# A change to a kernel

A Trainium2 kernel in raw Bass. Each change is traced through the code before it is run; then its result is given, and at the end why.

## The inputs

From the reference program:

~~~python
D_MODEL = 1024
BATCH = 1
SEQ = 128
DEPTH = 2
DEC_BATCH = 1
DEC_SEQ = 512
PAST_LEN = 128
GRID_W = 64
EPS = 1e-6
ROPE_BASE = 10000.0
Q_BLOCK = 128
N_BRANCH = 4
BRANCH_W = D_MODEL // 4
NA_HEADS = 4
NA_HEAD_DIM = 64
NA_KH = 8
NA_KW = 16
MLA_HEADS = 4
MLA_NOPE = 64
MLA_ROPE = 32
MLA_V = 64
MLA_Q_RANK = 384
MLA_KV_RANK = 256
DF_HEADS = 4
DF_HD = 32
DF_V = 64
SSM_HEADS = 4
SSM_P = 64
SSM_GROUPS = 2
SSM_N = 64
SSM_CONV = 3
SSM_CHUNK = 128
SSM_CONV_DIM = SSM_HEADS * SSM_P + 2 * SSM_GROUPS * SSM_N
N_EXPERTS = 16
EXPERT_FF = 1024
CAP_FACTOR = 2
IN_WIDTHS = (NA_HEADS * NA_HEAD_DIM, NA_HEADS * NA_HEAD_DIM, NA_HEADS * NA_HEAD_DIM,
             MLA_Q_RANK, MLA_KV_RANK, MLA_ROPE,
             DF_HEADS * 2 * DF_HD, DF_HEADS * 2 * DF_HD, DF_HEADS * DF_V,
             SSM_HEADS * SSM_P, SSM_HEADS * SSM_P, SSM_GROUPS * SSM_N, SSM_GROUPS * SSM_N, 2 * SSM_HEADS,
             N_BRANCH * D_MODEL)
IN_WIDTH = sum(IN_WIDTHS)
~~~

The reference program's inputs, by name, type and shape:

~~~text
x_prompt: float32 [1, 128, 1024]
x_sample: float32 [1, 512, 1024]
cache_na_k: float32 [1, 2, 128, 4, 64]
cache_na_v: float32 [1, 2, 128, 4, 64]
cache_mla_ckv: float32 [1, 2, 128, 256]
cache_mla_krope: float32 [1, 2, 128, 32]
cache_df_k: float32 [1, 2, 128, 4, 2, 32]
cache_df_v: float32 [1, 2, 128, 4, 64]
state_ssm: float32 [1, 2, 2, 4, 64, 64]
c: float32 [1, 1024]
c_ctx: float32 [1024]
mod_w: float32 [2, 1024, 6144]
mod_b: float32 [2, 6144]
norm1_g: float32 [2, 1024]
norm2_g: float32 [2, 1024]
w_in: float32 [2, 1024, 7080]
na_rel_bias: float32 [2, 4, 15, 31]
mla_q_norm_g: float32 [2, 384]
mla_kv_norm_g: float32 [2, 256]
mla_w_uq: float32 [2, 384, 384]
mla_w_ukv: float32 [2, 256, 512]
df_lambda: float32 [2, 4, 32]
df_subln_g: float32 [2, 64]
ssm_conv_w: float32 [2, 3, 512]
ssm_conv_b: float32 [2, 512]
ssm_dt_bias: float32 [2, 2, 4]
ssm_a_log: float32 [2, 2, 4]
ssm_d: float32 [2, 4]
ssm_norm_g: float32 [2, 256]
w_branch: float32 [2, 4, 256, 1024]
w_out: float32 [2, 1024, 1024]
router_w: float32 [2, 1024, 16]
exp_w_gate: float32 [2, 16, 1024, 1024]
exp_w_up: float32 [2, 16, 1024, 1024]
exp_w_down: float32 [2, 16, 1024, 1024]
final_norm_g: float32 [1024]
~~~

## The kernel

This version passes the check below. Parts that the changes do not touch are left out, as marked.

~~~python
import math
from contextlib import ExitStack, contextmanager
import numpy as np
# ... lines 4 to 9 stand in the diff
P = 128
D = 1024
KD = D // P
SAMPLE, PROMPT, CTX = 512, 128, 128
T = SAMPLE + PROMPT
NT = T // P
KEYS = SAMPLE + CTX + PROMPT
OWN_P = SAMPLE + CTX
# ... lines 18 to 22 left out
NE = 16
FF = 1024
CAP_S, CAP_P = 2 * SAMPLE // NE, 2 * PROMPT // NE
SLOTS = CAP_S + CAP_P
# ... lines 27 to 33 left out
GROUPS = ((0, 0, SAMPLE), (1, SAMPLE, T))
class Count:
    def __init__(self, sem):
        self.sem, self.n = sem, 0
    def mark(self, ins):
        self.n += 1
        ins.then_inc(self.sem, 1)
        return self.n
    def link(self, eng, ins):
        self.mark(ins)
        eng.wait_ge(self.sem, self.n)
class Load:
    def __init__(self, sem):
        self.sem, self.n = sem, 0
    def start(self, eng, out, in_):
        self.n += 1
        eng.dma_start(out, in_).then_inc(self.sem, 16)
# ... lines 51 to 54 left out
def stage(nc):
    with ExitStack() as own:
        sems = []
        def sem(name):
            s = own.enter_context(nc.semaphore(name))
            sems.append(s.num)
            return s
        def sb(name, shape, dt=F32):
            return own.enter_context(nc.sbuf_tensor(name, shape, dt))
        block = ExitStack()
        b = block.enter_context(nc.Block())
        yield b, sem, sb
        block.close()
        nc.all_engine_barrier(sems_to_clear=range(min(sems), max(sems) + 1))
def layer_row(ap, layer):
    names = " ".join(f"d{i}" for i in range(len(ap.shape) - 1))
    first, rest = ("d0", names.split(" ", 1)[1] if " " in names else "")
    return ap[bass.ds(layer, 1)].rearrange(f"l {names} -> (l {first}) {rest}".strip())
def chunk_columns(vec):
    return vec.rearrange("(c p) -> p c", p=P)
# ... lines 75 to 82 stand in the diff
V_END = V_LI + 2
FEATURE_CHUNKS = 20
M_V = FEATURE_CHUNKS * P
M_DT = M_V + 512
M_END = M_DT + 8
K_NA, K_DF, K_CKV, K_KR, K_N = 0, 2, 4, 6, 7
SXW = T + 4
SX_S, SX_P = 1, SAMPLE + 3
def pcol(t):
    return t * P if t < NT - 1 else SAMPLE + 2
def build(nc, io):
    with ExitStack() as whole:
        def sb(name, shape, dt=F32):
            return whole.enter_context(nc.sbuf_tensor(name, shape, dt))
        g = {}
        g["ps"] = whole.enter_context(nc.psum_tensor("ps", [P, 8, 512], F32))
        g["cst"] = sb("cst", [P, C_END])
        g["x"] = sb("x", [P, KD, T])
        g["h"] = sb("h", [P, KD, T])
        g["vec"] = sb("vec", [P, V_END])
        g["cond"] = sb("cond", [P, KD, 2])
        g["mod"] = sb("mod", [P, 48, 2])
        g["gs1"] = sb("gs1", [P, KD, 2])
        g["gs2"] = sb("gs2", [P, KD, 2])
        g["fin"] = sb("fin", [P, KD])
        begin(nc, io, g)
        with nc.Fori(0, DEPTH) as layer:
            modulation(nc, io, g, layer)
            norm(nc, g, "n1", g["gs1"], g["mod"][:, 0:8, :])
            with ExitStack() as mix:
                def mb(name, shape, dt=F32):
                    g[name] = mix.enter_context(nc.sbuf_tensor(name, shape, dt))
                mb("br", [P, 4, 2, T])
                with ExitStack() as heads:
                    def hb(name, shape, dt=F32):
                        g[name] = heads.enter_context(nc.sbuf_tensor(name, shape, dt))
# ... lines 119 to 124 left out
                    with ExitStack() as lat:
                        for name, shape in (("cq", [P, 3, T]), ("qn", [P, 2, T]), ("qr", [P, T]),
                                            ("kn", [P, 2, KEYS]), ("mv", [P, 6, 256])):
                            g[name] = lat.enter_context(nc.sbuf_tensor(name, shape, F32))
                        projections(nc, io, g, layer)
                        latent_heads(nc, io, g, layer)
                        attention(nc, io, g, layer)
                    ssm(nc, io, g, layer)
# ... lines 133 to 142 stand in the diff
        start_loads = Load(sem("start_loads"))
        @block.sync
        def _(sp):
            start_loads.start(sp, g["cst"][:], io["cst"])
            start_loads.start(sp, g["x"][:], io["x"])
            start_loads.start(sp, g["cond"][:], io["cond"])
            start_loads.start(sp, g["fin"][:], io["fin"])
            sp.wait_ge(start_loads.sem, start_loads.total)
def modulation(nc, io, g, layer):
    ps, vec, mod, cst = g["ps"], g["vec"], g["mod"], g["cst"]
    NCH, RING = 12, 4
    with stage(nc) as (block, sem, sb):
# ... lines 155 to 159 left out
        rows = sb("mod_rows", [2, NCH * 512])
# ... lines 161 to 164 left out
        src = layer_row(io["mod_w"], layer).rearrange("(k p) n -> p k n", p=P)
        @block.sync
        def _(sp):
            sp.dma_start(vec[:], layer_row(io["vec"], layer)).then_inc(vec_loaded, 16)
            for n in range(NCH):
                if n >= RING:
                    sp.wait_ge(chunk_done, n - RING + 1)
                sp.dma_start(w[:, n % RING], src[:, :, n * 512:(n + 1) * 512]).then_inc(w_loaded[n % RING], 16)
        @block.scalar
        def _(act):
            act.activation(e[:], g["cond"][:], ACT.Exp, scale=-1.0).then_inc(exp_done, 1)
        @block.tensor
        def _(pe):
# ... lines 178 to 195 left out
        def _(v):
# ... lines 197 to 200 left out
            for n in range(NCH):
                v.wait_ge(chunk_done, n + 1)
                v.tensor_copy(rows[:, n * 512:(n + 1) * 512], ps[0:2, n % 4, :]).then_inc(rows_done, 1)
# ... lines 204 to 211 left out
def norm(nc, g, name, gain, shift):
    ps, x, h, cst = g["ps"], g["x"], g["h"], g["cst"]
    with stage(nc) as (block, sem, sb):
# ... lines 215 to 222 left out
        def _(act):
# ... lines 224 to 239 left out
        def _(pe):
            for k in range(KD):
                pe.wait_ge(sq_ready, k + 1)
                pe.matmul(ps[:, 0, :], cst[:, C_ONE:C_ONE + P], sq[:, k % 2, 0:SAMPLE], start=(k == 0), stop=(k == KD - 1))
                pe.matmul(ps[:, 1, 0:PROMPT], cst[:, C_ONE:C_ONE + P], sq[:, k % 2, SAMPLE:T],
                          start=(k == 0), stop=(k == KD - 1)).then_inc(sq_used, 1)
        @block.vector
        def _(v):
            v.wait_ge(sq_used, KD)
            v.tensor_scalar(ms[:], ps[:, 0:2].rearrange("p a b -> p (a b)")[:, 0:T], 1.0 / D, EPS, ALU.mult, ALU.add).then_inc(ms_ready, 1)
            v.wait_ge(root_ready, 1)
            v.reciprocal(rstd[:], root[:]).then_inc(rstd_ready, 1)
            v.wait_ge(rstd_ready, 1)
            for k in range(KD):
                if k >= 2:
                    v.wait_ge(h_ready, k - 1)
                if shift is None:
                    v.scalar_tensor_tensor(out=xn[:, k % 2], in0=x[:, k], scalar=gain[:, k:k + 1], in1=rstd[:],
                                           op0=ALU.mult, op1=ALU.mult).then_inc(xn_ready, 1)
                else:
                    v.tensor_tensor(xn[:, k % 2], x[:, k], rstd[:], ALU.mult).then_inc(xn_ready, 1)
def projections(nc, io, g, layer):
    ps, h = g["ps"], g["h"]
# ... lines 263 to 274 left out
    with stage(nc) as (block, sem, sb):
# ... lines 276 to 280 left out
        src = layer_row(io["w_mix"], layer).rearrange("(k p) n -> p k n", p=P)
        ctx = Load(ctx_loaded)
        @block.sync
        def _(sp):
            for n in range(LOADS):
                if n >= RING:
                    sp.wait_ge(chunk_done, 4 * (n - RING + 1))
                sp.dma_start(w[:, n % RING], src[:, :, n * 512:(n + 1) * 512]).then_inc(w_loaded[n % RING], 16)
                if n == 0:
                    ctx.start(sp, kt[:, :, SAMPLE:OWN_P], layer_row(io["ctx_k"], layer))
                    ctx.start(sp, v_sb[:, 4, :], layer_row(io["ctx_v"], layer))
                    sp.dma_start(wdt[:], src[:, :, M_DT:M_END]).then_inc(dt_w_loaded, 16)
            sp.wait_ge(ctx_loaded, ctx.total)
        @block.tensor
        def _(pe):
# ... lines 296 to 321 left out
        def copy_out(eng, odd, copy, done):
            for i in range(FEATURE_CHUNKS + NT):
                if i % 2 != odd:
                    continue
                eng.wait_ge(chunk_done, i + 1)
# ... lines 327 to 337 left out
                last.then_inc(done, 1)
        @block.vector
        def _(v):
            copy_out(v, 0, v.tensor_copy, copied_v)
        @block.scalar
        def _(act):
            copy_out(act, 1, lambda o, i: act.activation(o, i, ACT.Copy), copied_a)
        @block.gpsimd
        def _(pool):
            pool.memset(sx[:, :, 0:1], 0.0)
            pool.memset(sx[:, :, SX_S + SAMPLE:SX_P], 0.0)
            pool.memset(sx[:, :, SXW - 1:SXW], 0.0).then_inc(pads, 1)
def latent_heads(nc, io, g, layer):
    ps, cst, vec, kt, qt, cq = g["ps"], g["cst"], g["vec"], g["kt"], g["qt"], g["cq"]
    qn, qr, kn, mv = g["qn"], g["qr"], g["kn"], g["mv"]
    SPLIT = ((0, SAMPLE, 0), (SAMPLE, T, OWN_P))
    def pair(b, n=T):
        return ps[:, b:b + 2].rearrange("p a b -> p (a b)")[:, 0:n]
    with stage(nc) as (block, sem, sb):
# ... lines 357 to 368 left out
        up_done, up_copied, turned, rotated = (
            sem(n) for n in ("up_done", "up_copied", "turned", "rotated"))
        units = []
        for c in range(3):
            dst = qn[:, c, :] if c < 2 else qr[:]
# ... lines 374 to 385 left out
        def _(sp):
            up.start(sp, wuq[:], layer_row(io["w_uq"], layer).rearrange("(k p) n -> p k n", p=P))
            up.start(sp, wukv[:], layer_row(io["w_ukv"], layer).rearrange("(k p) n -> p k n", p=P))
            sp.wait_ge(normed.sem, 1 + 3 + 4)
            sp.dma_start(layer_row(io["new_k"], layer), kt[:, :, OWN_P:KEYS]).then_inc(out_done, 16)
            sp.dma_start(layer_row(io["new_v"], layer), g["v"][:, 5, :]).then_inc(out_done, 16)
            sp.wait_ge(out_done, 32)
        @block.scalar
        def _(act):
            for c in range(3):
                act.activation(sq[:, c, :], cq[:, c, :], ACT.Square)
            for c in range(2):
                for a, z, ka in SPLIT:
                    last = act.activation(sq[:, 3 + c, a:z], kt[:, K_CKV + c, ka:ka + z - a], ACT.Square)
            last.then_inc(sq_ready, 1)
            act.wait_ge(ms_ready, 2)
            act.activation(root[:], ms[:], ACT.Sqrt).then_inc(root_ready, 1)
            for i in range(NU):
                act.wait_ge(up_done, i + 1)
                for dst, a, z in units[i][0]:
                    act.activation(dst, pair(2 * (i % 3), z), ACT.Copy).then_inc(up_copied, 1)
        @block.tensor
        def _(pe):
# ... lines 409 to 432 left out
        def _(v):
# ... lines 434 to 441 left out
            for c in range(2):
                for a, z, ka in SPLIT:
                    dst = kt[:, K_CKV + c, ka:ka + z - a]
# ... lines 445 to 454 left out
def attention(nc, io, g, layer):
    ps, cst, vec, kt, qt, br = g["ps"], g["cst"], g["vec"], g["kt"], g["qt"], g["br"]
    qn, qr, kn, mv, vv = g["qn"], g["qr"], g["kn"], g["mv"], g["v"]
    NA, MLA, DF = range(3)
    units = []
    for branch in (NA, MLA, DF):
        for hd in range(HEADS):
            lo, c = 64 * (hd % 2), hd // 2
            for t in range(NT):
                for comp in range(2 if branch == DF else 1):
# ... lines 465 to 474 left out
                    units.append(dict(branch=branch, hd=hd, t=t, comp=comp, parts=parts, vals=vals,
                                      scale=(64 ** -0.5, 96 ** -0.5, 32 ** -0.5)[branch],
                                      biased=branch == NA and t < NT - 1,
                                      first=comp == 0, last=branch != DF or comp == 1,
# ... lines 479 to 487 left out
    def out_place(u):
        x = units[u]
        lo = 64 * (x["hd"] % 2)
        return (br[lo:lo + 64, x["branch"], x["hd"] // 2, x["t"] * P:(x["t"] + 1) * P],
                ps[lo:lo + 64, 6 + outs[u] % 2, 0:P])
    with stage(nc) as (block, sem, sb):
# ... lines 494 to 516 left out
        chain = Count(sem("attention_vector_chain"))
        @block.sync
        def _(sp):
            sp.dma_start(bias[:], layer_row(io["bias"], layer)).then_inc(bias_loaded, 16)
        @block.tensor
        def _(pe):
            def score(u):
# ... lines 524 to 527 left out
                for a in range(k0, k1, 512):
                    z = min(a + 512, k1)
                    dst = scores(u, z - k0)[:, a - k0:z - k0]
# ... lines 531 to 593 left out
        def _(v):
# ... lines 595 to 605 left out
            def maximum(u):
# ... lines 607 to 612 left out
                if x["biased"]:
# ... lines 614 to 617 left out
                    chain.link(v, v.tensor_scalar(biased[:, u % 2, SAMPLE:n], src[:, SAMPLE:n], x["scale"], None, ALU.mult))
                    src = biased[:, u % 2, 0:n]
# ... lines 620 to 632 left out
            def copy_out(u):
                if units[u]["last"]:
                    v.wait_ge(out_done, u + 1)
                    dst, src = out_place(u)
# ... lines 637 to 651 left out
def ssm(nc, io, g, layer):
    ps, cst, vec, sx, sz, br = g["ps"], g["cst"], g["vec"], g["sx"], g["sz"], g["br"]
# ... lines 654 to 656 left out
    with stage(nc) as (block, sem, sb):
# ... lines 658 to 672 left out
        wd = sb("w_dif", [P, 4])
# ... lines 674 to 685 left out
        chain = Count(sem("ssm_vector_chain"))
# ... lines 687 to 689 left out
        def _(sp):
            sp.dma_start(state[:, 0], layer_row(io["state"], layer)).then_inc(state_loaded, 16)
            sp.wait_ge(y_added, 2 * NS)
            sp.dma_start(layer_row(io["new_state"], layer), state[:, 1]).then_inc(state_out, 16)
            sp.wait_ge(state_out, 16)
        @block.scalar
        def _(act):
# ... lines 697 to 721 left out
        def _(pe):
# ... lines 723 to 734 left out
            for t in range(NT):
                if t >= 1:
                    pe.wait_ge(bc_read, t)
                for gr in range(2):
                    lo = 64 * gr
# ... lines 740 to 743 left out
            for s, (dr, t) in enumerate(steps):
# ... lines 745 to 750 left out
                for hd in range(4):
                    lo, gl = 64 * (hd % 2), 64 * (hd // 2)
                    dst = ps[lo:lo + 64, 5 + 2 * (hd // 2), 0:P]
# ... lines 754 to 763 left out
        def _(v):
# ... lines 765 to 768 left out
            for c in range(4):
# ... lines 770 to 772 left out
                ins = v.scalar_tensor_tensor(out=xc[:, c], in0=sx[:, c, 2:2 + CW], scalar=w[2], in1=xc[:, c], op0=ALU.mult, op1=ALU.add)
# ... lines 774 to 778 left out
            v.tensor_scalar(dte[:], dte[:], 1.0, None, ALU.add).then_inc(dt_one, 1)
# ... lines 780 to 810 left out
            for s, (dr, t) in enumerate(steps):
# ... lines 812 to 814 left out
                v.tensor_copy(arep[:], a8[:, t, heads].unsqueeze(2).broadcast_to([P, 4, P])).then_inc(rep_ready, 1)
                v.wait_ge(dec_ready, 2 * s + 1)
                v.tensor_tensor(wd[:], along[:, :, lc], nac[:, t, heads], ALU.add).then_inc(wd_ready, 1)
# ... lines 818 to 824 left out
                for gr in range(2):
                    lo = 64 * gr
# ... lines 827 to 829 left out
                v.tensor_tensor(mm[:].rearrange("p (a b) c -> p a b c", a=2), dec[:].rearrange("p (a b) c -> p a b c", a=2),
                                gm[:, t, dr].unsqueeze(2).broadcast_to([P, 2, 2, P]), ALU.mult).then_inc(mix_ready, 1)
                v.wait_ge(y_done, s + 1)
                yt = y[:, :, t * P:(t + 1) * P]
                v.tensor_tensor(yt, yt, ps[:, 5:8:2, 0:P], ALU.add).then_inc(y_added, 1)
                for gr in range(2):
                    lo = 64 * gr
                    for m in range(2):
                        hd = 2 * gr + m
                        st = state[lo:lo + 64, t // 4, dr, m, :]
                        ins = v.scalar_tensor_tensor(out=st, in0=st, scalar=e0[lo:lo + 64, hd, lc:lc + 1],
# ... lines 841 to 848 left out
            v.tensor_scalar(yms[:], ps[:, 0:2].rearrange("p a b -> p (a b)")[:, 0:T], 1.0 / 256, EPS, ALU.mult, ALU.add).then_inc(yms_ready, 1)
# ... lines 850 to 854 left out
def merge(nc, io, g, layer):
    ps, x, h, br, mod = g["ps"], g["x"], g["h"], g["br"], g["mod"]
# ... lines 857 to 860 left out
    def pair(b):
        return ps[:, b:b + 2].rearrange("p a b -> p (a b)")[:, 0:T]
    with stage(nc) as (block, sem, sb):
        w = sb("merge_w", [P, RING, KD, 512])
        wb = sb("merge_wb", [P, 2, 2, D])
        eg = sb("gate_exp", [P, 2, T])
# ... lines 867 to 870 left out
        gate_done, proj_done, exp_done, gated, out_done, x_added = (
            sem("merge_" + n) for n in ("gate_done", "proj_done", "exp_done", "gated", "out_done", "x_added"))
        chain = Count(sem("merge_vector_chain"))
# ... lines 874 to 877 left out
        def _(sp):
            for i in range(10):
                if i >= RING:
                    sp.wait_ge(proj_done, 4 * (i - RING + 1))
                src = w_gate[:, :, i * 512:(i + 1) * 512] if i < 8 else w_out[:, :, (i - 8) * 512:(i - 7) * 512]
                sp.dma_start(w[:, i % RING], src).then_inc(w_loaded[i % RING], 16)
                if i < 8 and i % 2 == 0:
                    n = i // 2
                    if n >= 2:
                        sp.wait_ge(proj_done, 8 * (n - 1))
                    sp.dma_start(wb[:, n % 2], w_branch[n]).then_inc(wb_loaded[n % 2], 16)
        @block.tensor
        def _(pe):
            for u, (n, d) in enumerate(units):
# ... lines 892 to 902 left out
                last.then_inc(gate_done, 1)
# ... lines 904 to 912 left out
            for d in range(KD):
# ... lines 914 to 916 left out
                if d >= 4:
                    pe.wait_ge(x_added, d - 3)
# ... lines 919 to 924 left out
        def _(act):
            for u in range(NU):
                act.wait_ge(gate_done, u + 1)
                if u >= 2:
                    act.wait_ge(gated, u - 1)
                act.activation(eg[:, u % 2], pair(2 * (u % 2)), ACT.Exp, scale=-1.0).then_inc(exp_done, 1)
        @block.vector
        def _(v):
            for u, (n, d) in enumerate(units):
# ... lines 934 to 937 left out
                dst = mix[:, d] if n == 0 else prod[:, u % 2]
                v.tensor_tensor(dst, pair(4 + 2 * (u % 2)), eg[:, u % 2], ALU.mult).then_inc(gated, 1)
# ... lines 940 to 943 left out
            for d in range(KD):
# ... lines 945 to 948 left out
                last.then_inc(x_added, 1)
def router(nc, io, g, layer):
    ps, cst, h, htok, pos, aff = g["ps"], g["cst"], g["h"], g["htok"], g["pos"], g["aff"]
    with stage(nc) as (block, sem, sb):
# ... lines 953 to 963 left out
        rw_loaded, logits_done, tok_turned, tok_copied, arg_ready, exp_done, aff_ready, aff_turned, slot_ready, slot_turned = (
            sem("router_" + n) for n in ("w_loaded", "logits_done", "tok_turned", "tok_copied", "arg_ready", "exp_done",
                                         "aff_ready", "aff_turned", "slot_ready", "slot_turned"))
        chain = Count(sem("router_vector_chain"))
        @block.sync
        def _(sp):
            sp.dma_start(rw[:], layer_row(io["router_w"], layer).rearrange("(k p) n -> p k n", p=P)).then_inc(rw_loaded, 16)
        @block.tensor
        def _(pe):
# ... lines 973 to 978 left out
            for t in range(NT):
# ... lines 980 to 984 left out
                last.then_inc(tok_turned, 1)
# ... lines 986 to 994 left out
        def _(act):
            act.wait_ge(arg_ready, 1)
            act.activation(e[:], e[:], ACT.Exp).then_inc(exp_done, 1)
            for t in range(NT):
                act.wait_ge(tok_turned, t + 1)
                act.activation(htok[:, t, :], ps[:, 2 * (t % 2):2 * (t % 2) + 2].rearrange("p a b -> p (a b)"),
                               ACT.Copy).then_inc(tok_copied, 1)
        @block.vector
# ... lines 1003 to 1010 stand in the diff
            v.tensor_tensor(e[:], logits, mx[:].unsqueeze(2).broadcast_to([P, NT, NE]), ALU.subtract).then_inc(arg_ready, 1)
            v.wait_ge(exp_done, 1)
            link(v.tensor_reduce(su[:], e[:], AXX, ALU.add))
            link(v.reciprocal(rc[:], su[:]))
            v.tensor_tensor(aff[:, :, 0:NE], e[:], rc[:].unsqueeze(2).broadcast_to([P, NT, NE]), ALU.mult).then_inc(aff_ready, 1)
            v.wait_ge(aff_turned, 1)
            link(v.tensor_copy(left[:], ps[0:NE, 4:6].rearrange("p a b -> p (a b)")[:, 0:T]))
# ... lines 1018 to 1025 left out
            v.tensor_scalar(slot[:], slot[:], -1.0, None, ALU.add).then_inc(slot_ready, 1)
            v.wait_ge(slot_turned, 1)
            chain.mark(v.tensor_copy(pos[:, :, 0:NE], ps[:, 7, 0:NT * NE].rearrange("p (a b) -> p a b", a=NT)))
class LoopCount:
    def __init__(self, sem, i, per, base=0):
        self.sem, self.i, self.per, self.base, self.n = sem, i, per, base, 0
    def mark(self, ins):
        self.n += 1
        ins.then_inc(self.sem, 1)
# ... lines 1035 to 1177 stand in the diff
        y_out = sem("y_out")
        @block.sync
        def _(sp):
            sp.dma_start(io["y"], g["h"][:]).then_inc(y_out, 16)
            sp.wait_ge(y_out, 16)
def constants():
    c = np.zeros((P, C_END), np.float32)
    i, j = np.arange(P)[:, None], np.arange(P)[None, :]
# ... lines 1186 to 1193 left out
    start = np.clip(col - 8, 0, GRID_W - 16)
    c[:, C_WIN:C_WIN + GRID_W] = np.where((kc >= start) & (kc < start + 16), 0.0, -1e30)
    quarter = ROPE // 4
    inv = (10000.0 ** (-np.arange(quarter, dtype=np.float32) / quarter)).astype(np.float32)
    f = (np.arange(P) % ROPE) // 2
    tok = np.arange(SAMPLE)
    at = np.where(f[:, None] < quarter, (tok // GRID_W)[None, :], (tok % GRID_W)[None, :]).astype(np.float32)
# ... lines 1201 to 1206 stand in the diff
    def feat(x, chunks):
        return x.reshape(x.shape[0], chunks, P).transpose(2, 1, 0)
    def cols(x):
        return x.reshape(L, -1, P).transpose(0, 2, 1)
    def everywhere(x):
        x = x.reshape(L, 1, -1)
        return np.broadcast_to(x, (L, P, x.shape[2]))
# ... lines 1214 to 1219 left out
    o["vec"] = np.concatenate([
        cols(a["mod_b"]), cols(a["norm1_g"]), cols(a["norm2_g"]), cols(a["mla_q_norm_g"]), cols(a["mla_kv_norm_g"]),
        np.tile(a["df_subln_g"], (1, 2))[:, :, None], cw, cols(a["ssm_conv_b"]), everywhere(a["ssm_dt_bias"]),
# ... lines 1223 to 1234 left out
    rows = []
# ... lines 1236 to 1253 left out
def collect(r):
# ... lines 1255 to 1260 left out
    return (y[None, SAMPLE:], y[None, :SAMPLE], keys(K_NA, 2).reshape(1, L, PROMPT, HEADS, 64),
            nv[:, :, :256].reshape(1, L, PROMPT, HEADS, 64), keys(K_CKV, 2), keys(K_KR, 1)[..., :ROPE],
            keys(K_DF, 2).reshape(1, L, PROMPT, HEADS, 2, 32), nv[:, :, 256:].reshape(1, L, PROMPT, HEADS, 64), state)
def kernel(**inputs):
    import concourse.bacc as bacc
    from concourse.bass_utils import run_bass_kernel_spmd
    arrays = lay_out({n: np.asarray(v) for n, v in inputs.items()})
    nc = bacc.Bacc("TRN2", target_bir_lowering=False, num_devices=1)
# ... lines 1269 to 1274 stand in the diff
~~~

## The check

Each version is built for the chip and then run in the instruction-level simulator with its race detector on. The run must end, and the outputs must be finite and agree with the reference within bounds. A version can fail by a data race, a semaphore race, a deadlock, NaN or inf, wrong values, a read of memory that it has not written, or a refusal by the build. The simulator fills memory that was never written with NaN and refuses most reads of bytes that still belong to an earlier tile.

## Change 1, to the kernel above

~~~diff
--- before.py
+++ after.py
@@ -4,6 +4,7 @@
 import concourse.bass as bass
 from concourse import mybir
 F32 = mybir.dt.float32
+F32R = mybir.dt.float32r
 ALU = mybir.AluOpType
 ACT = mybir.ActivationFunctionType
 AXX = mybir.AxisListType.X
@@ -75,8 +76,8 @@
 C_ID, C_LE, C_GE, C_ROT, C_BLK, C_ONE, C_SLOT, C_WIN = 0, 128, 256, 384, 512, 640, 768, 768 + SLOTS
 C_COS = C_WIN + GRID_W
 C_SIN = C_COS + SAMPLE
-C_LAM = C_SIN + SAMPLE
-C_END = C_LAM + 1
+C_TOK = C_SIN + SAMPLE
+C_END = C_TOK + NT
 V_MODB, V_N1, V_N2, V_QG, V_KVG, V_SUB, V_CW, V_CB, V_DTB, V_ALOG, V_SD, V_SG, V_LAM = (
     0, 48, 56, 64, 67, 69, 70, 82, 86, 94, 102, 104, 106)
 V_LI = V_LAM + 128
@@ -133,10 +134,15 @@
                 merge(nc, io, g, layer)
             norm(nc, g, "n2", g["gs2"], g["mod"][:, 24:32, :])
             with ExitStack() as moe:
-                for name, shape in (("htok", [P, NT, D]), ("pos", [P, NT, NE + 1]), ("aff", [P, NT, NE + 1])):
-                    g[name] = moe.enter_context(nc.sbuf_tensor(name, shape, F32))
-                router(nc, io, g, layer)
+                for name, shape, dt in (("rows", [SLOTS, NE], mybir.dt.uint32), ("weight", [SLOTS, NE], F32)):
+                    g[name] = moe.enter_context(nc.sbuf_tensor(name, shape, dt))
+                with ExitStack() as route:
+                    for name, shape in (("htok", [P, NT, D]), ("pos", [P, NT, NE]), ("aff", [P, NT, NE])):
+                        g[name] = route.enter_context(nc.sbuf_tensor(name, shape, F32))
+                    router(nc, io, g, layer)
+                    choose(nc, io, g)
                 experts(nc, io, g, layer)
+            add_experts(nc, io, g)
         finish(nc, io, g)
 def begin(nc, io, g):
     with stage(nc) as (block, sem, sb):
@@ -1003,8 +1009,6 @@
         def _(v):
             link = lambda ins: chain.link(v, ins)
             logits = ps[:, 6, 0:NT * NE].rearrange("p (a b) -> p a b", a=NT)
-            chain.mark(v.memset(pos[:, :, NE:NE + 1], -1.0))
-            chain.mark(v.memset(aff[:, :, NE:NE + 1], 0.0))
             chain.mark(v.memset(ones[:], 1.0))
             v.wait_ge(logits_done, 1)
             link(v.tensor_reduce(mx[:], logits, AXX, ALU.max))
@@ -1035,143 +1039,247 @@
     def link(self, eng, ins):
         self.mark(ins)
         eng.wait_ge(self.sem, self.i * self.per + (self.base + self.n))
-def experts(nc, io, g, layer):
-    ps, cst, x, acc, htok, pos, aff, mod = (g[n] for n in ("ps", "cst", "x", "h", "htok", "pos", "aff", "mod"))
-    def pair(b, rows, n):
-        return ps[0:rows, b:b + 2].rearrange("p a b -> p (a b)")[:, 0:n]
+def choose(nc, io, g):
+    ps, cst, htok, pos, aff = g["ps"], g["cst"], g["htok"], g["pos"], g["aff"]
+    rows, weight = g["rows"], g["weight"]
     with stage(nc) as (block, sem, sb):
-        wg = sb("exp_wg", [P, KD, FF])
-        wu = sb("exp_wu", [P, KD, FF])
-        wd = sb("exp_wd", [P, KD, D])
-        pc = sb("pos_col", [P, NT])
-        fc = sb("aff_col", [P, NT])
-        pick = sb("pick", [P, NT, SLOTS])
-        give = sb("give", [P, NT, SLOTS])
-        give_t = sb("give_turned", [SLOTS, T])
-        xe = sb("xe", [SLOTS, D])
-        xet = sb("xe_turned", [P, KD, SLOTS])
-        hid = sb("hid", [SLOTS, FF])
-        hidt = sb("hid_turned", [P, KD, SLOTS])
-        ye = sb("ye", [SLOTS, D])
-        wg_loaded, wu_loaded, wd_loaded = sem("wg_loaded"), sem("wu_loaded"), sem("wd_loaded")
-        (picks_ready, gathered, gives_turned, xe_copied, give_copied, xe_turned, xet_copied, gate_done, up_done, gate_exp,
-         hid_ready, hid_turned, hidt_copied, down_done, ye_copied, chunk_scattered, chunk_added) = (
-            sem("exp_" + n) for n in (
-                "picks_ready", "gathered", "gives_turned", "xe_copied", "give_copied", "xe_turned", "xet_copied", "gate_done",
-                "up_done", "gate_exp", "hid_ready", "hid_turned", "hidt_copied", "down_done", "ye_copied", "chunk_scattered",
-                "chunk_added"))
-        chain_sem = sem("exp_vector_chain")
-        def expert_w(name, e):
-            a = io[name][bass.ds(layer, 1), bass.ds(e, 1)] if not isinstance(e, int) else io[name][bass.ds(layer, 1), e:e + 1]
-            return a.rearrange("l e (k p) n -> p (l e k) n", p=P)
+        info = sb("tok_info", [P, NT, NE, 2])
+        pick = sb("pick", [P, 2, NT, SLOTS])
+        zero = sb("zero_rows", [P, D])
+        zero_ready, info_ready, pick_ready, picked, slots_done, rows_out = (
+            sem("choose_" + n) for n in ("zero_ready", "info_ready", "pick_ready", "picked", "slots_done", "rows_out"))
+        @block.gpsimd
+        def _(pool):
+            pool.memset(zero[:], 0.0).then_inc(zero_ready, 1)
         @block.sync
         def _(sp):
-            def load(e, first):
-                for buf, name, used, loaded in ((wg, "exp_w_gate", gate_done, wg_loaded), (wu, "exp_w_up", up_done, wu_loaded),
-                                                (wd, "exp_w_down", down_done, wd_loaded)):
-                    if not first:
-                        sp.wait_ge(used, e)
-                    sp.dma_start(buf[:], expert_w(name, e)).then_inc(loaded, 16)
-            load(0, True)
-            with sp.Fori(1, NE) as e:
-                load(e, False)
+            sp.dma_start(io["tok_rows"].rearrange("(t p) d -> p t d", p=P), htok[:]).then_inc(rows_out, 16)
+            sp.wait_ge(zero_ready, 1)
+            for t in range(NT):
+                sp.dma_start(io["sum_rows"][t * P:(t + 1) * P, :], zero[:]).then_inc(rows_out, 16)
+            sp.wait_ge(rows_out, 16 * (NT + 1))
+        @block.vector
+        def _(v):
+            v.tensor_copy(info[:, :, :, 0], cst[:, C_TOK:C_TOK + NT].unsqueeze(2).broadcast_to([P, NT, NE]))
+            v.tensor_copy(info[:, :, :, 1], aff[:, :, 0:NE]).then_inc(info_ready, 1)
+            for e in range(NE):
+                if e >= 2:
+                    v.wait_ge(picked, e - 1)
+                v.tensor_tensor(pick[:, e % 2], cst[:, C_SLOT:C_SLOT + SLOTS].unsqueeze(1).broadcast_to([P, NT, SLOTS]),
+                                pos[:, :, e:e + 1].broadcast_to([P, NT, SLOTS]), ALU.is_equal).then_inc(pick_ready, 1)
+            v.wait_ge(picked, NE)
+            found = ps[0:SLOTS, 0, 0:2 * NE].rearrange("p (a b) -> p a b", b=2)
+            v.tensor_copy(rows[:], found[:, :, 0])
+            v.tensor_copy(weight[:], found[:, :, 1]).then_inc(slots_done, 1)
         @block.tensor
         def _(pe):
-            with pe.Fori(0, NE) as e:
-                pe.wait_ge(picks_ready, e + 1)
-                for half in range(2):
-                    for t in range(NT):
-                        last = pe.matmul(ps[0:SLOTS, half, :], pick[:, t, :], htok[:, t, half * 512:(half + 1) * 512],
-                                         start=(t == 0), stop=(t == NT - 1))
-                last.then_inc(gathered, 1)
+            pe.wait_ge(info_ready, 1)
+            for e in range(NE):
+                pe.wait_ge(pick_ready, e + 1)
                 for t in range(NT):
-                    last = pe.transpose(ps[0:SLOTS, 2 + t // 4, (t % 4) * P:(t % 4 + 1) * P], give[:, t, :], cst[:, C_ID:C_ID + P])
-                last.then_inc(gives_turned, 1)
-                pe.wait_ge(xe_copied, e + 1)
+                    last = pe.matmul(ps[0:SLOTS, 0, 2 * e:2 * e + 2], pick[:, e % 2, t, :], info[:, t, e, :],
+                                     start=(t == 0), stop=(t == NT - 1))
+                last.then_inc(picked, 1)
+def experts(nc, io, g, layer):
+    ps, cst, rows, weight = (g[n] for n in ("ps", "cst", "rows", "weight"))
+    UNITS, RAW, SPLIT = 6, 4, 2
+    WEIGHTS = ("exp_w_gate", "exp_w_up", "exp_w_down")
+    def pair(b, rows_, n):
+        return ps[0:rows_, b:b + 2].rearrange("p a b -> p (a b)")[:, 0:n]
+    def turned(b):
+        return ps[:, b:b + 2, 0:4 * SLOTS]
+    with stage(nc) as (block, sem, sb):
+        raw = sb("w_raw", [P, RAW, KD, 512])
+        whi = sb("w_hi", [P, SPLIT, KD, 512], F32R)
+        wlo = sb("w_lo", [P, SPLIT, KD, 512], F32R)
+        xe = sb("xe", [SLOTS, 2, D])
+        xhi = sb("xe_hi", [P, KD, SLOTS], F32R)
+        xlo = sb("xe_lo", [P, KD, SLOTS], F32R)
+        hid = sb("hid", [SLOTS, FF])
+        hhi = sb("hid_hi", [P, KD, SLOTS], F32R)
+        hlo = sb("hid_lo", [P, KD, SLOTS], F32R)
+        ye = sb("ye", [SLOTS, 2, D])
+        raw_loaded = [sem(f"raw_loaded{i}") for i in range(RAW)]
+        xe_loaded = [sem(f"xe_loaded{i}") for i in range(2)]
+        (split_free, hi_ready, lo_ready, xe_turned, xhi_ready, xlo_ready, gate_exp, hid_ready,
+         hid_turned, hhi_ready, hlo_ready, ye_free, ye_ready, down_free, rows_added) = (
+            sem("exp_" + n) for n in (
+                "split_free", "hi_ready", "lo_ready", "xe_turned", "xhi_ready", "xlo_ready",
+                "gate_exp", "hid_ready", "hid_turned", "hhi_ready", "hlo_ready", "ye_free", "ye_ready", "down_free",
+                "rows_added"))
+        chain_sem = sem("exp_vector_chain")
+        def each_pair(eng, body):
+            with eng.Fori(0, NE // 2 - 1) as q:
+                for j in range(2):
+                    body(q * 2 + j, q, j, False)
+            for j in range(2):
+                body(NE - 2 + j, NE // 2 - 1, j, j == 1)
+        @block.sync
+        def _(sp):
+            def load(e, j, u):
+                i = UNITS * j + u
+                src = io[WEIGHTS[u // 2]][bass.ds(layer, 1), bass.ds(e, 1)] if not isinstance(e, int) else \
+                    io[WEIGHTS[u // 2]][bass.ds(layer, 1), e:e + 1]
+                half = slice((u % 2) * 512, (u % 2 + 1) * 512)
+                sp.dma_start(raw[:, i % RAW], src.rearrange("l e (k p) n -> p (l e k) n", p=P)[:, :, half]).then_inc(
+                    raw_loaded[i % RAW], 16)
+            def expert(e, q, j, last_one):
+                for u in range(UNITS - RAW if last_one else UNITS):
+                    sp.wait_ge(lo_ready, e * UNITS + (u + 1))
+                    ahead = u + RAW
+                    load(e + ahead // UNITS, (j + ahead // UNITS) % 2, ahead % UNITS)
+            for u in range(RAW):
+                load(0, 0, u)
+            each_pair(sp, expert)
+        @block.gpsimd
+        def _(pool):
+            def gather(e):
+                pool.indirect_dma_start(out=xe[:, e % 2, :], out_offset=None, in_=io["tok_rows"],
+                                        in_offset=bass.IndirectOffsetOnAxis(rows[:, e:e + 1], 0)).then_inc(xe_loaded[e % 2], 16)
+            pool.sem_inc(ye_free, 2)
+            gather(0)
+            gather(1)
+            for e in range(NE):
+                if e + 2 < NE:
+                    pool.wait_ge(xe_turned, e + 1)
+                    gather(e + 2)
+                pool.wait_ge(ye_ready, e + 1)
+                pool.indirect_dma_start(out=io["sum_rows"], out_offset=bass.IndirectOffsetOnAxis(rows[:, e:e + 1], 0),
+                                        in_=ye[:, e % 2, :], in_offset=None, compute_op=ALU.add).then_inc(rows_added, 16)
+                pool.wait_ge(rows_added, 16 * (e + 1))
+                pool.sem_inc(ye_free, 1)
+        @block.tensor
+        def _(pe):
+            def turn_tokens(e, q, j):
+                pe.wait_ge(xe_loaded[j], q * 16 + 16)
                 for k in range(KD):
-                    last = pe.transpose(ps[:, k // 4, (k % 4) * SLOTS:(k % 4 + 1) * SLOTS], xe[:, k * P:(k + 1) * P],
+                    last = pe.transpose(ps[:, 4 + k // 4, (k % 4) * SLOTS:(k % 4 + 1) * SLOTS], xe[:, j, k * P:(k + 1) * P],
                                         cst[0:SLOTS, C_ID:C_ID + SLOTS])
                 last.then_inc(xe_turned, 1)
-                pe.wait_ge(xet_copied, e + 1)
-                for w, loaded, done, b in ((wg, wg_loaded, gate_done, 4), (wu, wu_loaded, up_done, 6)):
-                    pe.wait_ge(loaded, 16 * e + 16)
-                    for half in range(2):
-                        for k in range(KD):
-                            last = pe.matmul(ps[0:SLOTS, b + half, :], xet[:, k, :], w[:, k, half * 512:(half + 1) * 512],
-                                             start=(k == 0), stop=(k == KD - 1))
-                    last.then_inc(done, 1)
+            def unit(e, j, u, bank, hi, lo):
+                s = (UNITS * j + u) % SPLIT
+                pe.wait_ge(lo_ready, e * UNITS + (u + 1))
+                for k in range(KD):
+                    pe.matmul(ps[0:SLOTS, bank, :], hi[:, k, :], whi[:, s, k, :], start=(k == 0), stop=False)
+                    pe.matmul(ps[0:SLOTS, bank, :], hi[:, k, :], wlo[:, s, k, :], start=False, stop=False)
+                    last = pe.matmul(ps[0:SLOTS, bank, :], lo[:, k, :], whi[:, s, k, :], start=False, stop=(k == KD - 1))
+                last.then_inc(split_free, 1)
+            def expert(e, q, j, last_one):
+                pe.wait_ge(xlo_ready, e + 1)
+                for u in range(4):
+                    unit(e, j, u, u, xhi, xlo)
+                if not last_one:
+                    turn_tokens(e + 1, q + 1 if j else q, 1 - j)
                 pe.wait_ge(hid_ready, e + 1)
+                pe.wait_ge(down_free, e + 1)
                 for k in range(KD):
-                    last = pe.transpose(ps[:, k // 4, (k % 4) * SLOTS:(k % 4 + 1) * SLOTS], hid[:, k * P:(k + 1) * P],
+                    last = pe.transpose(ps[:, 6 + k // 4, (k % 4) * SLOTS:(k % 4 + 1) * SLOTS], hid[:, k * P:(k + 1) * P],
                                         cst[0:SLOTS, C_ID:C_ID + SLOTS])
                 last.then_inc(hid_turned, 1)
-                pe.wait_ge(hidt_copied, e + 1)
-                pe.wait_ge(give_copied, e + 1)
-                pe.wait_ge(wd_loaded, 16 * e + 16)
-                for half in range(2):
-                    for k in range(KD):
-                        last = pe.matmul(ps[0:SLOTS, 2 + half, :], hidt[:, k, :], wd[:, k, half * 512:(half + 1) * 512],
-                                         start=(k == 0), stop=(k == KD - 1))
-                last.then_inc(down_done, 1)
-                pe.wait_ge(ye_copied, e + 1)
-                for k in range(KD):
-                    if k >= 2:
-                        pe.wait_ge(chunk_added, e * KD + (k - 1))
-                    b = 4 + 2 * (k % 2)
-                    pe.matmul(ps[:, b, :], ye[:, k * P:(k + 1) * P], give_t[:, 0:SAMPLE], start=True, stop=True)
-                    pe.matmul(ps[:, b + 1, 0:PROMPT], ye[:, k * P:(k + 1) * P], give_t[:, SAMPLE:T],
-                              start=True, stop=True).then_inc(chunk_scattered, 1)
-                pe.wait_ge(chunk_added, e * KD + KD)
+                pe.wait_ge(hlo_ready, e + 1)
+                for u in (4, 5):
+                    unit(e, j, u, 2 + u, hhi, hlo)
+            pe.sem_inc(split_free, SPLIT)
+            turn_tokens(0, 0, 0)
+            each_pair(pe, expert)
         @block.scalar
         def _(act):
-            with act.Fori(0, NE) as e:
-                act.wait_ge(gathered, e + 1)
-                act.activation(xe[:], pair(0, SLOTS, D), ACT.Copy).then_inc(xe_copied, 1)
-                act.wait_ge(gives_turned, e + 1)
-                act.activation(give_t[:], pair(2, SLOTS, T), ACT.Copy).then_inc(give_copied, 1)
-                act.wait_ge(gate_done, e + 1)
-                act.activation(hid[:], pair(4, SLOTS, FF), ACT.Exp, scale=-1.0).then_inc(gate_exp, 1)
-                act.wait_ge(down_done, e + 1)
-                act.activation(ye[:], pair(2, SLOTS, D), ACT.Copy).then_inc(ye_copied, 1)
+            def split_hi(e, q, j, u):
+                if u == UNITS:
+                    e, q, j, u = e + 1, q + j, 1 - j, 0
+                i = UNITS * j + u
+                act.wait_ge(raw_loaded[i % RAW], q * (16 * 2 * UNITS // RAW) + 16 * (i // RAW + 1))
+                act.wait_ge(split_free, e * UNITS + (u + 1))
+                act.activation(whi[:, i % SPLIT], raw[:, i % RAW], ACT.Copy).then_inc(hi_ready, 1)
+            def tokens_hi(e):
+                act.wait_ge(xe_turned, e + 1)
+                act.activation(xhi[:].rearrange("p (a b) c -> p a (b c)", a=2), turned(4), ACT.Copy).then_inc(xhi_ready, 1)
+            def expert(e, q, j, last_one):
+                for u in (1, 2, 3):
+                    split_hi(e, q, j, u)
+                act.wait_ge(split_free, e * UNITS + (SPLIT + 2))
+                act.activation(hid[:], pair(0, SLOTS, FF), ACT.Exp, scale=-1.0).then_inc(gate_exp, 1)
+                split_hi(e, q, j, 4)
+                split_hi(e, q, j, 5)
+                act.wait_ge(hid_turned, e + 1)
+                act.activation(hhi[:].rearrange("p (a b) c -> p a (b c)", a=2), turned(6), ACT.Copy).then_inc(hhi_ready, 1)
+                if not last_one:
+                    tokens_hi(e + 1)
+                    split_hi(e, q, j, UNITS)
+                act.wait_ge(split_free, e * UNITS + (SPLIT + UNITS))
+                act.wait_ge(ye_free, e + 1)
+                act.activation(ye[:, j, :], pair(6, SLOTS, D), ACT.Copy, scale=weight[:, bass.ds(e, 1)] if not isinstance(e, int)
+                               else weight[:, e:e + 1]).then_inc(ye_ready, 1)
+                act.sem_inc(down_free, 1)
+            act.sem_inc(down_free, 1)
+            tokens_hi(0)
+            split_hi(0, 0, 0, 0)
+            each_pair(act, expert)
         @block.vector
         def _(v):
-            def picks(e, chain):
-                if isinstance(e, int):
-                    pcol_, acol = pos[:, :, e:e + 1], aff[:, :, e:e + 1]
-                else:
-                    pcol_, acol = pos[:, :, bass.ds(e, 1)], aff[:, :, bass.ds(e, 1)]
-                chain.mark(v.tensor_copy(pc[:].unsqueeze(2), pcol_))
-                chain.link(v, v.tensor_copy(fc[:].unsqueeze(2), acol))
-                chain.link(v, v.tensor_tensor(pick[:], cst[:, C_SLOT:C_SLOT + SLOTS].unsqueeze(1).broadcast_to([P, NT, SLOTS]),
-                                              pc[:].unsqueeze(2).broadcast_to([P, NT, SLOTS]), ALU.is_equal))
-                v.tensor_tensor(give[:], pick[:], fc[:].unsqueeze(2).broadcast_to([P, NT, SLOTS]), ALU.mult).then_inc(picks_ready, 1)
-            start = LoopCount(chain_sem, 0, 0)
-            start.mark(v.memset(acc[:], 0.0))
-            picks(0, start)
-            with v.Fori(0, NE) as e:
-                chain = LoopCount(chain_sem, e, 6, base=start.n)
-                v.wait_ge(xe_turned, e + 1)
-                v.tensor_copy(xet[:].rearrange("p (a b) c -> p a (b c)", a=2), ps[:, 0:2, 0:4 * SLOTS]).then_inc(xet_copied, 1)
-                v.wait_ge(gives_turned, e + 1)
-                picks(e + 1, chain)
+            def split_lo(e, j, u):
+                if u == UNITS:
+                    e, j, u = e + 1, 1 - j, 0
+                i = UNITS * j + u
+                v.wait_ge(hi_ready, e * UNITS + (u + 1))
+                v.tensor_tensor(wlo[:, i % SPLIT], raw[:, i % RAW], whi[:, i % SPLIT].bitcast(F32), ALU.subtract).then_inc(lo_ready, 1)
+            def tokens_lo(e):
+                v.wait_ge(xhi_ready, e + 1)
+                v.tensor_tensor(xlo[:].rearrange("p (a b) c -> p a (b c)", a=2), turned(4),
+                                xhi[:].bitcast(F32).rearrange("p (a b) c -> p a (b c)", a=2), ALU.subtract).then_inc(xlo_ready, 1)
+            def expert(e, q, j, last_one):
+                chain = LoopCount(chain_sem, e, 3)
+                for u in (1, 2, 3):
+                    split_lo(e, j, u)
                 v.wait_ge(gate_exp, e + 1)
                 chain.link(v, v.tensor_scalar(hid[:], hid[:], 1.0, None, ALU.add))
                 chain.link(v, v.reciprocal(hid[:], hid[:]))
-                chain.link(v, v.tensor_tensor(hid[:], hid[:], pair(4, SLOTS, FF), ALU.mult))
-                v.wait_ge(up_done, e + 1)
-                v.tensor_tensor(hid[:], hid[:], pair(6, SLOTS, FF), ALU.mult).then_inc(hid_ready, 1)
-                v.wait_ge(hid_turned, e + 1)
-                v.tensor_copy(hidt[:].rearrange("p (a b) c -> p a (b c)", a=2), ps[:, 0:2, 0:4 * SLOTS]).then_inc(hidt_copied, 1)
+                chain.link(v, v.tensor_tensor(hid[:], hid[:], pair(0, SLOTS, FF), ALU.mult))
+                split_lo(e, j, 4)
+                v.wait_ge(split_free, e * UNITS + (SPLIT + 4))
+                v.tensor_tensor(hid[:], hid[:], pair(2, SLOTS, FF), ALU.mult).then_inc(hid_ready, 1)
+                v.wait_ge(hhi_ready, e + 1)
+                v.tensor_tensor(hlo[:].rearrange("p (a b) c -> p a (b c)", a=2), turned(6),
+                                hhi[:].bitcast(F32).rearrange("p (a b) c -> p a (b c)", a=2), ALU.subtract).then_inc(hlo_ready, 1)
+                if not last_one:
+                    tokens_lo(e + 1)
+                split_lo(e, j, 5)
+                if not last_one:
+                    split_lo(e, j, UNITS)
+                assert chain.n == chain.per
+            tokens_lo(0)
+            split_lo(0, 0, 0)
+            each_pair(v, expert)
+def add_experts(nc, io, g):
+    ps, cst, x, mod = g["ps"], g["cst"], g["x"], g["mod"]
+    with stage(nc) as (block, sem, sb):
+        tok = sb("sum_tok", [P, NT, D])
+        loaded = [sem(f"sum_loaded{t}") for t in range(NT)]
+        tok_turned, x_added = sem("sum_turned"), sem("sum_added")
+        @block.sync
+        def _(sp):
+            for t in range(NT):
+                sp.dma_start(tok[:, t, :], io["sum_rows"][t * P:(t + 1) * P, :]).then_inc(loaded[t], 16)
+        @block.tensor
+        def _(pe):
+            for t in range(NT):
+                pe.wait_ge(loaded[t], 16)
+                if t >= 4:
+                    pe.wait_ge(x_added, t - 3)
                 for k in range(KD):
-                    v.wait_ge(chunk_scattered, e * KD + (k + 1))
-                    v.tensor_tensor(acc[:, k, :], acc[:, k, :], pair(4 + 2 * (k % 2), P, T), ALU.add).then_inc(chunk_added, 1)
-                assert chain.n == chain.per
-            v.wait_ge(chunk_added, KD * NE)
-            for k in range(KD):
-                for grp, a, z in GROUPS:
-                    last = v.scalar_tensor_tensor(out=x[:, k, a:z], in0=acc[:, k, a:z], scalar=mod[:, 40 + k, grp:grp + 1],
-                                                  in1=x[:, k, a:z], op0=ALU.mult, op1=ALU.add)
-            last.then_inc(chain_sem, 1)
+                    last = pe.transpose(ps[:, 2 * (t % 4) + k // 4, (k % 4) * P:(k % 4 + 1) * P],
+                                        tok[:, t, k * P:(k + 1) * P], cst[:, C_ID:C_ID + P])
+                last.then_inc(tok_turned, 1)
+        @block.vector
+        def _(v):
+            for t in range(NT):
+                grp = int(t == NT - 1)
+                v.wait_ge(tok_turned, t + 1)
+                for k in range(KD):
+                    dst = x[:, k, t * P:(t + 1) * P]
+                    last = v.scalar_tensor_tensor(out=dst, in0=ps[:, 2 * (t % 4) + k // 4, (k % 4) * P:(k % 4 + 1) * P],
+                                                  scalar=mod[:, 40 + k, grp:grp + 1], in1=dst, op0=ALU.mult, op1=ALU.add)
+                last.then_inc(x_added, 1)
 def finish(nc, io, g):
     norm(nc, g, "nf", g["fin"], None)
     with stage(nc) as (block, sem, sb):
@@ -1201,6 +1309,7 @@
     angle = at * inv[f % quarter][:, None]
     c[:, C_COS:C_COS + SAMPLE] = np.cos(angle)
     c[:, C_SIN:C_SIN + SAMPLE] = np.sin(angle)
+    c[:, C_TOK:C_TOK + NT] = np.arange(NT)[None, :] * P + np.arange(P)[:, None]
     return c
 def lay_out(a):
     L = DEPTH
@@ -1269,6 +1378,8 @@
     io = {n: nc.dram_tensor(f"in_{n}", a.shape, mybir.dt.from_np(a.dtype), kind="ExternalInput").ap() for n, a in arrays.items()}
     for n, shape in OUTS.items():
         io[n] = nc.dram_tensor(f"out_{n}", shape, F32, kind="ExternalOutput").ap()
+    for n in ("tok_rows", "sum_rows"):
+        io[n] = nc.dram_tensor(n, (T, D), F32).ap()
     build(nc, io)
     r = run_bass_kernel_spmd(nc, [{f"in_{n}": a for n, a in arrays.items()}], core_ids=[0])
     return tuple(np.ascontiguousarray(v) for v in collect(r.results[0]))
~~~

### Trace

**Step 1. The hunks, in order.**
- `F32R` is added.
- `C_LAM` (one column) becomes `C_TOK` (NT = 5 columns), so `C_END` grows by 4.
- `build`: `rows` [80,16] uint32 and `weight` [80,16] live for the MoE part. `htok`, `pos`, `aff` are freed after `choose`. `add_experts` is called last.
- Router: two memsets of column NE are gone, and pos/aff are NE wide.
- `choose`: `info`, `pick` ring of 2, `zero`, PSUM bank 0, DRAM `tok_rows` and `sum_rows`, six semaphores.
- `experts`: raw ring 4, hi/lo ring 2, gather and scatter-add by Pool, banks 0-7, 22 semaphores.
- `add_experts`: `tok`, all eight banks, five load semaphores plus two.
- `constants` fills `C_TOK`; `kernel` declares two internal DRAM tensors.

**Step 2. Constants and router.** `C_TOK` = 768+80+64+512+512 = 1936 and `C_END` = 1941. Column t holds `t*128 + p`, which matches `"(t p) d -> p t d"`. No printed line still names `C_LAM`; omitted lines cannot be checked. The removed memsets were `chain.mark` calls, and `Count` recomputes its waits from `self.n`, so no constant goes stale. The old reader of column NE was `picks(e + 1, chain)`, which is removed. `choose` reads only `0:NE`, which the router writes.

**Step 3. SBUF space in `experts`.** Persistent bytes: cst 7764, x 20480, h 20480, vec 236*4 = 944, cond 64, mod 384, gs1 64, gs2 64, fin 32, giving 50276. rows and weight add 128, giving 50404. Stage bytes: raw 65536, whi 32768, wlo 32768, xe 8192, xhi 2560, xlo 2560, hid 4096, hhi 2560, hlo 2560, ye 8192, giving 161792. The total is 212196. The Trainium skill's SBUF page gives 224 − 16, about 208 KiB usable. About 600 bytes remain. Rounding cst and vec up to 32 bytes costs 28. It fits, narrowly; builder constants of a few words would still fit.

**Step 4. `choose`.** For e = 0 and 1 no wait is needed. At e = 2 `v.wait_ge(picked, 1)` frees slot 0; at e = 15 it waits for 14, so expert 13 is done with slot 1. Is the bank shared by sixteen `start=True` groups a hazard? Groups run one after another, each closed before the next starts, in disjoint columns 2e:2e+2. `start` clears bits, not data, so finished sums stay. DVE reads after `picked` 16, all 32 columns written. One-hot products give exact integers up to 639 for the uint32 copy. Could rows repeat within an expert? Slots are distinct ranks per expert, 64 plus 16; the lines computing ranks are partly omitted. The DRAM writes end at `rows_out` 16*6 = 96: one `tok_rows` DMA plus five zero DMAs. zero is ready before its reads. `htok` is released only after the stage barrier.

**Step 5. Raw loads.** Let G be the global unit, 12q+i. ACT waits `q*48 + 16*(i//4+1)` on slot i%4. G = 0 needs 16, G = 4 needs 32, G = 12 (q=1, i=0) needs 64, its fourth load of slot 0. G = 95: q=7, i=11, needs 336+48 = 384, the 24th load. SP waits `lo_ready` G+1 before reloading with G+4, so hi and lo have both read. One load per slot is in flight. The last expert loads only ahead = 4, 5. At e = 14 u = 2..5 load expert 15. The total is 96 units.

**Step 6. Split ring.** `pe.sem_inc(split_free, SPLIT)` gives 2. The hi copy of G waits G+1, so units through G−2 have finished and slot G%2 is free. The lo write waits `hi_ready` G+1, inheriting that. For expert 0: gate Exp waits 4 (units 0, 1), hid multiply waits 6 (units 0-3), ye waits 8 (all six). These agree with banks 0,1; 2,3; 6,7.

**Step 7. Deadlock walk.** ACT opens with `tokens_hi(0)`, `split_hi(0)`, and DVE follows. Units 0-3 drain through splits 1-3. Split 4 needs unit 2, split 5 needs unit 3; both lo predecessors are issued before the DVE's blocking waits. Then hid is turned, hhi and hlo are made. PE unit 4 needs lo 5 in count, already done. ACT does `tokens_hi(1)`, then unit 6's hi needs unit 4. DVE does `tokens_lo(1)`, lo 5, lo 6. Unit 5 needs lo 6 in count, which DVE supplies without needing unit 5. ye then runs. At e = 2 ye needs `ye_free` 3, met by the first scatter. Pool's gather 2 waits `xe_turned` 1. No cycle appears. For e = 15 the skips agree on PE, ACT and DVE.

**Step 8. PSUM and buffer reuse.** Tokens for e+1 overwrite banks 4,5 after PE passed `xlo_ready` e+1. `xe_turned` follows units 0-3 in PE order, so xhi and xlo may be rewritten. Banks 0-3 are reused after `hid_ready`. hhi is rewritten after ACT waited for all six units; hid after `hid_turned`.

**Step 9. Is `act.sem_inc(down_free, 1)` too early?** The Trainium skill's PSUM page warns that a sequencer increment can fire while the engine instruction before it runs. So it does not prove ye's read of banks 6,7 ended. PE's next write there also sits behind `pe.wait_ge(hid_ready, e + 1)`. That increment needs `gate_exp` for the new expert, an ACT instruction behind ye in a strict FIFO. That line orders the banks without `down_free`.

**Step 10. Pool DMAs.** Each xe slot has its own semaphore. `turn_tokens` for e+1 uses q or q+1 with slot 1−j: e = 1 (q=0, j=1) turns 2 with wait 32 on slot 0, its second gather. Scatter-adds read and modify DRAM, where overlap would lose updates. `pool.wait_ge(rows_added, 16 * (e + 1))` serialises them, and only then is ye released. Plain zeros landed in the previous stage.

**Step 11. Operand legality.** The F32R operands are written as F32R by ACT or DVE, and both matmul sides are F32R. DVE subtracts use at most one PSUM input and start at partition 0. No accumulation is in a low dtype. hi*hi + hi*lo + lo*hi drops only lo*lo. The ye copy takes `scale=weight[:, bass.ds(e, 1)]`, a [80,1] pointer at a register offset. The Trainium skill does not say whether that is refused; it is the riskiest build item. DVE `chain` has three links per expert and `per` = 3.

**Step 12. `add_experts`.** Banks are 2*(t%4) + k//4. t = 4 reuses 0,1 after `x_added` 1. Group 1 applies at t = 4, the prompt. Each tile has its own load semaphore. h no longer needs zeroing.

**Step 13. Weighing.** No race, cycle or unwritten read was found. Residual risks are the narrow SBUF margin and the dynamic scale pointer. The riskiest new access is the reuse of banks 6,7, closed by `pe.wait_ge(hid_ready, e + 1)`. A pass is forecast.

Verdict before the run: it passes the check (chance of passing: 77 in 100).

### Result

The version failed with a semaphore race.

~~~text
SemaphoreRace: Pool (I-7900) drains, which waits for semaphore $226 xe_loaded0 to reach 256, the software DGE's count for the DMAs it queued on it, but the semaphore is at 128 after being decremented or cleared without a dma_reset: on hardware Pool is still waiting (dma_reset the semaphore before clearing it).
~~~

## Trying a fix

The message says that Pool's drain wants `xe_loaded0` at 256, the software DGE's own total, while the semaphore reads 128. `gather` queues eight DMAs per slot and layer, 8 * 16 = 128. `stage` clears its semaphores at `sems_to_clear` after layer 0, but the DGE's total runs on: 128 + 128 = 256 in layer 1. Change 1 set this off with the `xe_loaded` line and `pool.indirect_dma_start`. `xe_loaded1` has the same arithmetic, and `rows_added` would want 512 against 256. A repair can let these three keep their counts, or reset the DGE first. No printed line shows the call for `dma_reset`, so they are allocated in `build`, outside every stage's clear, and their waits add the layer's share. All other printed DMAs run on sync.

~~~diff
--- before.py
+++ after.py
@@ -107,4 +107,5 @@
         g["gs2"] = sb("gs2", [P, KD, 2])
         g["fin"] = sb("fin", [P, KD])
+        g["pool_sems"] = [whole.enter_context(nc.semaphore(n)) for n in ("xe_loaded0", "xe_loaded1", "exp_rows_added")]
         begin(nc, io, g)
         with nc.Fori(0, DEPTH) as layer:
@@ -1101,11 +1102,11 @@
         ye = sb("ye", [SLOTS, 2, D])
         raw_loaded = [sem(f"raw_loaded{i}") for i in range(RAW)]
-        xe_loaded = [sem(f"xe_loaded{i}") for i in range(2)]
+        *xe_loaded, rows_added = g["pool_sems"]
         (split_free, hi_ready, lo_ready, xe_turned, xhi_ready, xlo_ready, gate_exp, hid_ready,
-         hid_turned, hhi_ready, hlo_ready, ye_free, ye_ready, down_free, rows_added) = (
+         hid_turned, hhi_ready, hlo_ready, ye_free, ye_ready, down_free) = (
             sem("exp_" + n) for n in (
                 "split_free", "hi_ready", "lo_ready", "xe_turned", "xhi_ready", "xlo_ready",
                 "gate_exp", "hid_ready", "hid_turned", "hhi_ready", "hlo_ready", "ye_free", "ye_ready", "down_free",
-                "rows_added"))
+                ))
         chain_sem = sem("exp_vector_chain")
         def each_pair(eng, body):
@@ -1147,10 +1148,10 @@
                 pool.indirect_dma_start(out=io["sum_rows"], out_offset=bass.IndirectOffsetOnAxis(rows[:, e:e + 1], 0),
                                         in_=ye[:, e % 2, :], in_offset=None, compute_op=ALU.add).then_inc(rows_added, 16)
-                pool.wait_ge(rows_added, 16 * (e + 1))
+                pool.wait_ge(rows_added, layer * (16 * NE) + 16 * (e + 1))
                 pool.sem_inc(ye_free, 1)
         @block.tensor
         def _(pe):
             def turn_tokens(e, q, j):
-                pe.wait_ge(xe_loaded[j], q * 16 + 16)
+                pe.wait_ge(xe_loaded[j], layer * (8 * NE) + (q * 16 + 16))
                 for k in range(KD):
                     last = pe.transpose(ps[:, 4 + k // 4, (k % 4) * SLOTS:(k % 4 + 1) * SLOTS], xe[:, j, k * P:(k + 1) * P],
~~~

The three semaphores now end layer 1 at 256, 256 and 512, equal to the DGE's totals, and each wait starts from layer * 128 or layer * 256. They are taken before any stage, so likely lie outside each stage's cleared range; the allocator is not printed. Risks are that range, the sum of two loop variables in PE's wait, and three more semaphores held in the other stages. No SBUF is added. A pass is the likelier outcome. Chance of passing: 77 in 100.

The patched version passed the check.

The pass bears out the cause: with the three semaphores kept out of the clear, both layers run to the end, and PE's wait on a sum of two loop variables builds. That the cleared ranges miss them is shown only by this run, since the allocator is not printed; the patched version was not run on a chip. The patch cures the fault and gives up no overlap. The offset for `rows_added` was not tested alone.

## Why change 1 failed

The deciding rule comes from the message: a semaphore counted by the software DGE may not be cleared without a `dma_reset` and then used again by DMAs issued from Pool, because the DGE's own count is not cleared with it.

Before the change, the printed stages started their DMAs on `sp` and Pool did only memsets, so in the printed lines no such count met the clear.

On a chip the message says Pool would still be waiting, a hang. That was not run.

The trace in hindsight. Step 10 is true within one layer but stopped too soon. It closed the Pool DMAs with "Each xe slot has its own semaphore" and with `pool.wait_ge(rows_added, 16 * (e + 1))`, both counted inside one layer. It took for granted that the clear at the end of `stage` returns such a semaphore to a clean start. No step followed any semaphore through `sems_to_clear` into the second trip of `nc.Fori(0, DEPTH)`.

The printed code showed where to look: `sem("...")` appends to `sems`, the barrier clears that range, and these are the first DMAs issued from Pool in any printed line. The rule about the software DGE's count came only with the message.

The space sum of step 3, the raw-load counts of step 5 and the split counts of step 6 hold. Step 13's forecast of a pass was wrong. It ranked a bank reuse as the riskiest new access and left the software DGE's count off its list of risks.

To carry over. When DMAs issued from Pool signal a semaphore that is cleared or decremented and then used again, by a loop or by straight code, compare its value at Pool's next drain with the total the software DGE has queued on it. A `dma_reset` before the clear cures a mismatch; so does letting the semaphore keep its count, with each wait on it adding what earlier uses left there.
